# A change to a kernel

A Trainium2 kernel in Tile. Each change is traced through the code before it is run; then its result is given, and at the end why.

## The inputs

From the reference program:

~~~python
D_MODEL = 1024
BATCH = 1
SEQ = 256
DEPTH = 2
N_MIXERS = 2
HEAD_DIM = 128
GDN_HEADS = D_MODEL // HEAD_DIM
GDN_CONV = 4
GDN_CHUNK = 64
NSA_Q_HEADS = D_MODEL // HEAD_DIM
NSA_KV_HEADS = NSA_Q_HEADS // 4
CMP_LEN = 32
CMP_STRIDE = 16
SLC_BLOCK = 64
SLC_TOPK = 16
WINDOW = 512
NSA_Q_BLOCK = 64
MEM_TOKENS = 256
MEM_HEADS = 4
NUM_BUCKETS = 32
MAX_DISTANCE = 128
D_FF = ((8 * D_MODEL // 3 + 255) // 256) * 256
FFN_CONV = 3
MEM_WIDTH = MEM_HEADS * HEAD_DIM
MIX_WIDTH = D_MODEL + MEM_WIDTH
GDN_COLS = 4 * GDN_HEADS * HEAD_DIM + 2 * GDN_HEADS
NSA_KV_WIDTH = NSA_KV_HEADS * HEAD_DIM
NSA_COLS = NSA_Q_HEADS * HEAD_DIM + 6 * NSA_KV_WIDTH + 3 * NSA_Q_HEADS
N_GDN = (DEPTH + 1) // 2
N_NSA = DEPTH // 2
EPS = 1e-6
GRID_W = 64
CTX_LEN = 256
HEAD_DIM_2 = 64
ATTN_WIDTH = D_MODEL // 2
N_Q_HEADS = ATTN_WIDTH // HEAD_DIM_2
N_KV_HEADS = 2
Q_GROUP = N_Q_HEADS // N_KV_HEADS
KV_WIDTH = N_KV_HEADS * HEAD_DIM_2
ATTN_SCALE = HEAD_DIM_2 ** -0.5
Q_BLOCK = 128
N_MOD = 9
def setup_inputs(seed=0):
    out = dict(first_inputs(seed))
    for name, value in second_inputs(seed + 1).items():
        if name != "x":
            out[name + "_2"] = value
    return out
def setup_inputs(seed=0):
    import zlib
    import numpy as np
    out = dict(_drawn_inputs(seed))
    spreads = {}
    factors = {'norm_mix_w': 3.047,
     'norm_ffn_w': 2.767,
     'mem_norm_w': 8.0,
     'gdn_norm_w': 4.857,
     'nsa_cmp_pos_k': 8.0,
     'nsa_cmp_pos_v': 10.825,
     'ffn_conv_b': 4.04,
     'ctx_2': 5.216,
     'b_mod_2': 3.765,
     'qk_norm_g_2': 8.0,
     'pool_scale_2': 5.241,
     'v_norm_g_2': 5.536,
     'b_sp_2': 5.444,
     'rel_bias': 2.908}
    for name, (base, spread) in spreads.items():
        noise = np.random.default_rng([zlib.crc32(name.encode()), seed]).standard_normal(out[name].shape)
        drawn = base * np.exp(spread * noise) if base else spread * noise
        out[name] = __import__('jax').numpy.asarray(drawn.astype(out[name].dtype))
    for name, factor in factors.items():
        out[name] = (out[name] * factor).astype(out[name].dtype)
    return out
~~~

## The kernel

This version passes the check below. Parts that the changes do not touch are left out, as marked.

~~~python
import math
from contextlib import ExitStack, nullcontext
from itertools import chain
import numpy as np
import concourse.bass as bass
import concourse.tile as tile
from concourse import mybir
from concourse._compat import with_exitstack
F32 = mybir.dt.float32
F32R = mybir.dt.float32r
BF16 = mybir.dt.bfloat16
AF = mybir.ActivationFunctionType
OP = mybir.AluOpType
AX = mybir.AxisListType
P = 128
D = 1024
S = 256
KD = D // P
DFF = 2816
NFC = DFF // 256
EPS = 1e-6
NEG = -1.0e30
C_ID, C_TRIU, C_FLIP, C_MASK, C_ROPE, C_POOL = 0, 128, 256, 384, 544, 800
C_END = C_POOL + 2048
# ... lines 25 to 40 left out
    ss = np.stack([-si, si], 2).reshape(S, 64)
# ... lines 42 to 58 left out
def bc(ap, dim, n):
    return ap.unsqueeze(dim).to_broadcast([*ap.shape[:dim], n, *ap.shape[dim:]])
def view(ap, shape):
    names = "abcd"[:len(shape)]
    return ap.rearrange(f"p ({' '.join(names)}) -> p {' '.join(names)}", **dict(zip(names[1:], shape[1:])))
def interleave(gens, width):
    gens, live = list(gens), []
    while gens or live:
        while gens and len(live) < width:
            live.append(gens.pop(0))
        for g in list(live):
            if next(g, live) is live:
                live.remove(g)
def play(gens):
    for g in gens:
        next(g, None)
def pipeline(items, first, second, ahead):
    done = []
    for i in range(len(items) + ahead):
        if i < len(items):
            done.append(first(*items[i]))
        if i >= ahead:
            second(*items[i - ahead], done[i - ahead])
class Cols:
    def __init__(self, hi, lo):
        self.hi, self.lo = hi, lo
        self.rest = []
    def finish(self):
        while self.rest:
            self.rest.pop(0)()
    def k(self, k, sl=slice(None)):
        if sl.start != 0:
            self.finish()
        return self.hi[k // 4][:, k % 4, sl], self.lo[k // 4][:, k % 4, sl]
class Ahead:
    def __init__(self, load):
        self.load, self.w = load, None
    def start(self):
        if self.w is None:
            self.w = self.load()
        return self.w
class Net:
    def __init__(self, ctx, tc, a, out):
        self.ctx, self.tc, self.nc, self.a, self.out = ctx, tc, tc.nc, a, out
        pool = lambda name, **k: ctx.enter_context(tc.tile_pool(name=name, **k))
        self.cst = pool("cst", bufs=1)
        self.wp = pool("wp", bufs=3)
        self.pg = pool("pg", bufs=20)
        self.scp = pool("scp", bufs=8)
        self.sm = pool("sm", bufs=4)
        self.mp = pool("mp", bufs=2)
        self.ps = pool("ps", bufs=8, space=bass.MemoryType.PSUM)
        self.dr = pool("dr", bufs=1, space=bass.MemoryType.DRAM)
        self.n = 0
        self.fill = None
        self.hold = None
    def page(self, name, shape=(1024,), dt=F32):
        self.n += 1
        t = self.pg.tile([P, 1024], dt, tag="pg", name=f"{name}{self.n}")
        n = int(np.prod(shape))
        return t[:, :n] if len(shape) == 1 else view(t[:, :n], shape)
    def sc(self, dt=F32):
        self.n += 1
        return self.scp.tile([P, 512], dt, tag="sc", name=f"sc{self.n}")
    def small(self, tag, n, bufs=None):
        self.n += 1
        return self.sm.tile([P, n], F32, tag=tag, name=f"{tag}{self.n}", bufs=bufs)
    def bank(self, tag="ps"):
        self.n += 1
        return self.ps.tile([P, 512], F32, tag=tag, bufs=7 if tag == "ps" else 1, name=f"{tag}{self.n}")
    def cols(self, name):
        mk = lambda s: [self.page(name + s, (4, S), F32R) for _ in range(2)]
        return Cols(mk("h"), mk("l"))
    def first_constants(self):
        nc = self.nc
        self.c3 = self.cst.tile([P, 384], F32, name="c3")
# ... lines 135 to 138 left out
        self.pick = self.cst.tile([P, 34], F32, name="pick")
        nc.vector.memset(self.pick, 0.0)
        nc.vector.memset(self.pick[:, 1::2], 1.0)
        self.mhalf = self.cst.tile([P, 16], F32, name="mhalf")
        nc.vector.memset(self.mhalf, -0.5)
        self.phalf = self.cst.tile([P, 4], F32, name="phalf")
        nc.vector.memset(self.phalf, 0.5)
        self.vec = self.cst.tile([P, 512], F32, name="vec")
        self.vcol = {}
        self.vectors([("norm_mix_w", 16)], 3 * P + 88)
    def vectors(self, group, c0):
# ... lines 150 to 152 left out
        for name, n in group:
            if name[-1] in "01" and name.startswith("ffn_conv"):
                src = a[name[:-1]][int(name[-1])]
            else:
                src = a[name]
            nc.sync.dma_start(t[r:r + n], src.flatten().rearrange("(r c) -> r c", c=P))
# ... lines 159 to 163 left out
    def constants(self):
        nc = self.nc
        nc.sync.dma_start(self.c3[:, 128:384], self.a["cst"][:, 128:384])
        self.eye4 = self.cst.tile([P, 32], F32, name="eye4")
        nc.vector.tensor_reduce(self.eye4, self.ident.rearrange("p (j b) -> p b j", j=4), axis=AX.X, op=OP.add)
        self.ones = self.cst.tile([P, 4], F32, name="ones")
# ... lines 170 to 178 left out
    def v(self, name, o, n):
        c = self.vcol[name] + o
        return self.vec[:, c:c + n]
    def bcast(self, vec, out):
        self.nc.sync.dma_start(out, vec.unsqueeze(0).to_broadcast([P, vec.shape[0]]))
        return out
    def w(self, src, shape, pages=False):
        self.n += 1
        kk, n = shape
        raw = self.wp.tile([P, 2048], F32, tag="raw", name=f"raw{self.n}")[:, :kk * n]
        rv = view(raw, shape)
        srcs = src if isinstance(src, list) else [src]
        q = P // len(srcs)
        for i, x in enumerate(srcs):
# ... lines 193 to 195 left out
        else:
            hi, lo = (self.wp.tile([P, 2048], F32R, tag=f"w{x}", name=f"w{x}{self.n}")[:, :kk * n] for x in "hl")
            hi, lo = ([x[:, i * kk * n // 2:(i + 1) * kk * n // 2] for i in range(2)] for x in (hi, lo))
        m = kk * n // 2
        for i in range(2):
            rh = raw[:, i * m:(i + 1) * m]
            with self.held():
                self.nc.scalar.activation(hi[i], rh, AF.Copy)
            for j in range(2):
# ... lines 205 to 208 left out
    def wk(self, w, k, sl=slice(None)):
        return w[k][0][:, sl], w[k][1][:, sl]
    def split(self, hi, lo, src):
        self.nc.scalar.activation(hi, src, AF.Copy)
        self.nc.vector.tensor_tensor(lo, src, hi.bitcast(F32), op=OP.subtract)
    def held(self):
        return nullcontext() if self.hold is None else self.tc.issue_after(self.hold)
    def mm(self, *a, **k):
        self.last = self.nc.tensor.matmul(*a, **k).ins
    def tr(self, *a, **k):
        self.last = self.nc.tensor.transpose(*a, **k).ins
    def step(self, n=1):
        if self.fill is not None:
            with self.tc.issue_after(self.last):
                for _ in range(n):
                    next(self.fill, None)
    def steps(self):
        while True:
            self.step()
            yield
    def mm3(self, out, l, r, start, stop):
        mm = self.mm
        mm(out, l[0], r[0], start=start, stop=False)
        mm(out, l[0], r[1], start=False, stop=False)
        mm(out, l[1], r[0], start=False, stop=stop)
    def rstd(self, ss, n, scale, tag):
        r = self.small(tag, n)
        self.nc.vector.tensor_scalar(r, ss, scale, EPS, op0=OP.mult, op1=OP.add)
        self.nc.gpsimd.tensor_tensor(r, r, self.mhalf[:, :n], op=OP.pow)
        return r
    def sumsq(self, x):
        ss = self.small("ss", 2)
        for c in range(2):
            self.nc.scalar.activation(self.sc(BF16), x[:, c * 512:(c + 1) * 512], AF.Square, scale=1.0 / 32,
                                      accum_out=ss[:, c:c + 1])
        return ss
    def sumsq4(self, x, out):
        junk = self.sc()
        for i in range(4):
            self.nc.scalar.activation(junk[:, i * P:(i + 1) * P], x[:, i * P:(i + 1) * P], AF.Square,
                                      accum_out=out[:, i:i + 1])
    def row_rstd(self, ss):
        r = self.small("rr", 1)
        self.nc.vector.tensor_scalar(r, ss[:, 0:1], ss[:, 1:2], EPS, op0=OP.add, op1=OP.add)
        self.nc.gpsimd.tensor_tensor(r, r, self.mhalf[:, :1], op=OP.pow)
        return r
    def norm_t(self, x, t, outs, ss=None, later=False):
        nc = self.nc
        r = self.row_rstd(self.sumsq(x) if ss is None else ss)
        tok = slice(t * P, (t + 1) * P)
        xn = [self.sc() for _ in range(2)]
        nc.vector.tensor_scalar(xn[0], x[:, :512], r, None, op0=OP.mult)
        nc.scalar.activation(xn[1], x[:, 512:], AF.Copy, scale=r)
        if later:
            outs[0][2].rest.append(lambda: self.norm_cols(xn, tok, outs))
        else:
            self.norm_cols(xn, tok, outs)
    def norm_cols(self, xn, tok, outs):
        nc = self.nc
        for b in range(2):
            ps = view(self.transpose4([xn[b][:, k * P:(k + 1) * P] for k in range(4)]), (4, P))
            for gain, shift, o in outs:
                tmp = view(self.sc(), (4, P))
                for i in range(4):
                    k = 4 * b + i
                    g, f = gain[:, k:k + 1], 0.0 if shift is None else shift[:, k:k + 1]
                    if b == 0:
                        nc.vector.tensor_scalar(tmp[:, i], ps[:, i], g, f, op0=OP.mult, op1=OP.add)
                    else:
                        nc.scalar.activation(tmp[:, i], ps[:, i], AF.Identity, scale=g, bias=f)
                    if i % 2:
                        j = slice(i - 1, i + 1)
                        self.split(o.hi[b][:, j, tok], o.lo[b][:, j, tok], tmp[:, j])
    def transpose4(self, ins):
        ps = self.bank()
        for i, x in enumerate(ins):
            r, c = x.shape
            self.tr(ps[:c, i * P:i * P + r], x, self.ident[:r, :r])
        return ps
    def wcols(self, src, c0, n, pages=False):
        return self.w(src[:, c0:c0 + n].rearrange("(k p) c -> p k c", p=P), [KD, n], pages)
    def ws(self, w, h, f, out):
        sl = slice(f * P, (f + 1) * P)
        for k in range(KD):
            self.mm3(out, self.wk(w, k, sl), h.k(k), k == 0, k == KD - 1)
    def xs(self, w, h, t, out):
        sl = slice(t * P, (t + 1) * P)
        for k in range(KD):
            self.mm3(out, h.k(k, sl), w[k], k == 0, k == KD - 1)
    def feature_steps(self, src, c0, n, h, consume):
        for g in range(n // 256):
            w = self.wcols(src, c0 + g * 256, 256)
            ps = self.bank()
            for f in range(2):
                self.ws(w, h, f, ps[:, f * S:(f + 1) * S])
                if f:
                    consume(2 * g, ps)
                yield
    def feature_rows(self, *args):
        for _ in self.feature_steps(*args):
            pass
    def w512(self, src, c0, pages=False):
        return [self.w(src[q * 512:(q + 1) * 512, c0:c0 + 512].rearrange("(k p) c -> p k c", p=P), [4, 512], pages)
                for q in range(2)]
    def token_steps(self, src, c0, h, consume, w=None, halves=False):
        w = self.w512(src, c0) if w is None else w
        for t in range(2):
            ps = self.bank()
            for k in range(KD):
                self.mm3(ps, h.k(k, slice(t * P, (t + 1) * P)), w[k // 4][k % 4], k == 0, k == KD - 1)
                if halves and k == 3:
                    yield
            consume(t, ps)
            yield
    def token_rows(self, *args):
        for _ in self.token_steps(*args):
            pass
# ... lines 326 to 347 left out
    def down(self, *args, **kwargs):
        for _ in self.down_steps(*args, **kwargs):
            pass
    def down_steps(self, nk, wsrc, lhs, done, streams=1, ahead=None, between={}, steps=()):
        acc = {}
        pend = []
        def half(i, w, hs, t, s, c):
            h = hs[s][t]
            for k in range(2):
                cs = slice(c * 512, (c + 1) * 512)
                self.mm3(acc[s, t][c], (h[0][:, k], h[1][:, k]), self.wk(w, k, cs),
                         i == 0 and k == 0, i == nk - 1 and k == 1)
        def run(i, w, hs, t):
            for s in range(streams):
                if i == 0:
                    acc[s, t] = [self.bank("fill" if s and t and c else "ps") for c in range(2)]
                for c in range(2):
                    half(i, w, hs, t, s, c)
                    yield
        for i in range(nk):
            w = self.w(wsrc(i), [2, D], i == nk - 1)
            hs = [lhs(s, i) for s in range(streams)]
            yield from run(i, w, hs, 0)
            if i in steps:
                self.step()
            pend.append((i, w, hs))
            if i in between:
                between[i]()
            if 0 < i < nk - 2:
                yield from run(*pend.pop(0), 1)
            if ahead is not None and i == nk - 3:
                ahead.start()
        done(0, 0, acc[0, 0])
        for s in range(streams):
            for c in range(2):
                for p in pend:
                    half(*p, 1, s, c)
                    yield
            if s == 0:
                done(0, 1, acc[0, 1])
        self.late = [lambda s=s, t=t: done(s, t, acc[s, t]) for s in range(1, streams) for t in range(2)]
    def rows2(self, i, wsrc):
        return wsrc[i * 256:(i + 1) * 256].rearrange("(k p) c -> p k c", p=P)
    def ffn_ahead(self, w_up):
        return Ahead(lambda: [self.wcols(w_up, DFF + g * 256, 256, True) for g in range(2)])
    def ffn(self, hs, w_up, w_down, done, conv=None, first=None, ahead=None, between={}, middle=None, steps=()):
        nc = self.nc
        n = len(hs)
        pages = [self.page("hid") for _ in range((n * NFC + 1) // 2)]
        hid = [[pages[(s * NFC + g) // 2][:, (s * NFC + g) % 2 * 512:][:, :512] for g in range(NFC)] for s in range(n)]
        early, turns = {}, []
        if n == 1:
            w = first.start()
            vb = [self.bank() for _ in range(2)]
            for t in range(2):
# ... lines 403 to 405 left out
                if not t:
                    self.step()
                    hs[0].finish()
                    self.step()
                else:
                    turns.pop(0)()
                row = self.sc()
                nc.scalar.activation(row, ps, AF.Copy)
                def turn(t=t, row=row):
                    for g in range(2):
                        for f in range(2):
                            self.tr(vb[g][:, f * S + t * P:f * S + (t + 1) * P],
                                    row[:, (2 * g + f) * P:(2 * g + f + 1) * P], self.ident)
                turns.append(turn)
            early = {0: vb[0], 1: vb[1]}
        for g in range(NFC):
            if g in between:
                with self.tc.issue_after(self.last):
                    between[g]()
            gates, vals, w = [None] * n, [None] * n, [None] * 2
            order = [(half, s) for half in range(2) for s in reversed(range(n))]
            if g == 0:
                order.sort(key=lambda x: -x[1])
            for half, s in order:
                if half and g in early:
                    vals[0] = early[g]
                    continue
                if w[half] is None:
                    w[half] = self.wcols(w_up, half * DFF + g * 256, 256)
                ps = self.bank()
                for f in range(2):
                    self.ws(w[half], hs[s], f, ps[:, f * S:(f + 1) * S])
                    if turns:
                        turns.pop(0)()
                    if g in steps:
                        self.step()
                if half:
                    vals[s] = ps
                    continue
                y = gates[s] = self.sc()
                if conv is None:
                    nc.scalar.activation(y, ps, AF.Silu)
                    continue
                cw, cb = conv
                for f in range(2):
                    tap = lambda j: self.v(cw, j * 22 + 2 * g + f, 1)
                    p_, y_ = ps[:, f * S:(f + 1) * S], y[:, f * S:(f + 1) * S]
                    nc.scalar.activation(y_, p_, AF.Identity, scale=tap(2), bias=self.v(cb, 2 * g + f, 1))
                    for j in (1, 0):
                        d = 2 - j
                        nc.vector.scalar_tensor_tensor(y_[:, d:], p_[:, :S - d], tap(j), y_[:, d:],
                                                       op0=OP.mult, op1=OP.add)
                nc.scalar.activation(y, y, AF.Silu)
            for s in range(n):
                nc.vector.tensor_tensor(hid[s][g], vals[s], gates[s], op=OP.mult)
        def lhs(s, i):
            hi, lo = self.sc(F32R), self.sc(F32R)
            self.split(hi, lo, hid[s][i])
            hi, lo = view(hi, (2, S)), view(lo, (2, S))
            return [(hi[:, :, t * P:(t + 1) * P], lo[:, :, t * P:(t + 1) * P]) for t in range(2)]
        if middle is not None:
            middle()
        self.down(NFC, lambda i: self.rows2(i, w_down), lhs, done, n, ahead)
    def mem_norm(self, layer):
        h = self.cols("mem")
        for t in range(2):
            m = self.page("m")
            self.nc.sync.dma_start(m, self.a["mem"][0, t * P:(t + 1) * P])
            self.norm_t(m, t, [(self.v("mem_norm_w", layer * 8, 8), None, h)], None, True)
        return h
    def mem_kv(self, layer, h):
        nc = self.nc
        km, vm = self.page("km", (4, S)), self.page("vm", (2, 512))
        src = self.a["mem_w_kv"][layer]
        keys = self.feature_steps(src, 0, 512, h,
                                  lambda f0, ps: nc.scalar.activation(km[:, f0:f0 + 2], view(ps, (2, S)), AF.Copy))
        def steps():
            yield from keys
            yield from self.token_steps(src, 512, h, lambda t, ps: nc.scalar.activation(vm[:, t], ps, AF.Copy))
        return (km, vm), steps()
    def mem_attend(self, qm, kv):
        nc = self.nc
# ... lines 488 to 507 left out
    def softmax(self, s):
        nc = self.nc
        _, a, n = s.shape
        mx, sm = self.small("mx", 8), self.small("smx", 8)
        nc.vector.tensor_reduce(mx[:, :a], s, axis=AX.X, op=OP.max, negate=True)
        p = view(self.sc(), (a, n))
        for i in range(a):
            nc.scalar.activation(p[:, i], s[:, i], AF.Exp, bias=mx[:, i:i + 1], accum_out=sm[:, i:i + 1])
        nc.vector.reciprocal(sm[:, :a], sm[:, :a])
        for i in range(a):
            nc.vector.tensor_scalar(p[:, i], p[:, i], sm[:, i:i + 1], None, op0=OP.mult)
        return p
    def gdn(self, h, first):
# ... lines 521 to 524 left out
        G = 4
# ... lines 526 to 529 left out
        def zgate(c, w=None, halves=False):
            z.append(self.page("z", (2, 512)))
            return self.token_steps(src, 3 * D + c * 512, h, lambda t, ps: nc.scalar.activation(
                z[c][:, t], ps, AF.Silu), w, halves)
# ... lines 534 to 559 left out
        def decays():
            ps = self.bank()
            mm(ps[:, 0:16], self.triu, g, start=True, stop=True)
            mm(ps[:, 16:32], self.ones[:, 0:1].to_broadcast([P, P]), g, start=True, stop=True)
            nc.vector.tensor_copy(gc, ps[:, 0:16])
            tt(kd, ps[:, 16:32], gc, op=OP.subtract)
            nc.scalar.activation(kd, kd, AF.Exp)
            nc.scalar.activation(egc, gc, AF.Exp)
            ts(negc, egc, -1.0, None, op0=OP.mult)
        def conv_steps(j, nm):
            dst = [self.page(nm, (8, P)) for _ in range(2)]
            def conv(f0, ps):
                y = self.sc()
                for f in range(2):
                    tap = lambda i: self.v("gdn_conv_w", i * 24 + j * 8 + f0 + f, 1)
                    p_, y_ = ps[:, f * S:(f + 1) * S], y[:, f * S:(f + 1) * S]
                    nc.scalar.activation(y_, p_, AF.Copy, scale=tap(3))
                    for i in (2, 1, 0):
                        d = 3 - i
                        stt(y_[:, d:], p_[:, :S - d], tap(i), y_[:, d:], op0=OP.mult, op1=OP.add)
                for n in range(2):
                    nc.scalar.activation(dst[n][:, f0:f0 + 2], view(y, (2, S))[:, :, n * P:(n + 1) * P], AF.Silu)
# ... lines 582 to 584 left out
        LT, AT = {}, {}
# ... lines 586 to 623 left out
        def levels():
            two = [self.mp.tile([P, 2048], F32, tag="mraw", name=f"lev{i}") for i in range(2)]
            T, L, V = (two[0][:, i * 512:(i + 1) * 512] for i in range(3))
# ... lines 627 to 629 left out
            Q = [slice(32 * b, 32 * b + 32) for b in range(4)]
# ... lines 631 to 635 left out
            def masked(lev):
                m = ms[:, lev % 2]
                tt(heads(m), heads(L), bc(mask[:, lev * 32:(lev + 1) * 32], 1, 16), op=OP.mult)
                return m
# ... lines 640 to 731 left out
        KD_, NKV, U = flat(kT[0]), [flat(x) for x in vT], LT
# ... lines 733 to 799 left out
    def nsa_load(self):
        nc, a = self.nc, self.a
        tab, hot = self.rows = self.page("tab"), self.page("hot")
        nc.vector.memset(tab[0:33, 0:8], NEG)
        nc.sync.dma_start(tab[0:32, 0:8], a["rel_bias"])
        nc.sync.dma_start(hot[:33, :512], a["onehot"])
    def nsa_bias(self):
# ... lines 807 to 812 left out
        scratch = self.dr.tile([8, 512], F32, name="rev")
        nc.sync.dma_start(scratch, hot[:8, 512:])
        self.rows = []
# ... lines 816 to 820 left out
    def nsa_flip(self, i):
        o = self.page("bias")
        for j in range(2):
            sl = slice(j * 512, (j + 1) * 512)
            ps = self.bank()
            self.mm(ps, self.flip, self.rows[i][:, sl], start=True, stop=True)
            self.nc.scalar.activation(o[:, sl], ps, AF.Copy)
        self.bias.append(view(o, (8, P)))
    def compress(self, kc, pos, w1, w2, feature_major, o):
# ... lines 830 to 839 left out
        for hf in range(2):
            self.n += 1
            raw = view(self.wp.tile([P, 2048], F32, tag="raw", name=f"raw{self.n}")[:, :2048], (16, P))
# ... lines 843 to 854 left out
        hid = self.sc()[:, :30]
# ... lines 856 to 865 left out
    def nsa_ahead(self):
        return Ahead(lambda: [self.wcols(self.a["nsa_w_in"][0], c0, 256, True) for c0 in (1792, 2304)])
    def nsa(self, h, first):
# ... lines 869 to 900 left out
        gates, qm = self.tail_rows(src, 2560, 24, h)
        gates = gates.rearrange("p t c -> p (t c)")
        nc.scalar.activation(gates, gates, AF.Exp, scale=-1.0)
        ts(gates, gates, 1.0, None, op0=OP.add)
        nc.vector.reciprocal(gates, gates)
        gates = view(gates, (2, 8, 3))
        bias = self.bias
        qT = [self.page("q", (4, S)) for _ in range(2)]
        def queries(g):
            return self.feature_steps(src, g * 512, 512, h, lambda f0, ps: nc.scalar.activation(
                qT[g][:, f0:f0 + 2], two(ps), AF.Copy, scale=P ** -0.5))
        mix = [None, None]
        def unit(t, g):
# ... lines 914 to 973 left out
            for j in range(2):
                for k in range(t + 1):
# ... lines 976 to 978 left out
                    if first:
                        po = self.bank()
                    mm(po, *pend, start=first, stop=False)
                    pend, first = (vt[:, j, k, g * P:(g + 1) * P], pt), False
                    yield
            mm(po, *pend, start=False, stop=True)
            self.split(mix[t][0][:, hs], mix[t][1][:, hs], view(po, (4, P)))
        for _ in queries(0):
# ... lines 987 to 991 left out
        return mix, mo, {i: lambda x=x: play(x) for i, x in enumerate(
            [[C, m2, m3, C], [m2, m3, C, E], [m3, E], [E, E, E, E, E]])}
    def mixed(self, layer, mix, mo, done, ahead, between={}):
        order = (4, 5, 0, 1, 2, 3)
        def lhs(s, i):
            i = order[i]
            if i < 4:
                return [(m[0][:, 2 * i:2 * i + 2], m[1][:, 2 * i:2 * i + 2]) for m in mix]
            j = 2 * i - 8
            return [(m[:, 0, j:j + 2], m[:, 1, j:j + 2]) for m in mo]
        self.down(6, lambda i: self.rows2(order[i], self.a["w_out"][layer]), lhs, done, 1, ahead, between)
    def residual(self, rows, then, gates=None, scale=1.0):
        nc = self.nc
        def done(s, t, banks):
            ss = self.small("ss", 2)
            for c in range(2):
                cs = slice(c * 512, (c + 1) * 512)
                x = rows[s][t][:, cs]
                if gates is None:
                    nc.vector.tensor_tensor(x, x, banks[c], op=OP.add)
                else:
                    tmp = self.sc()
                    nc.vector.tensor_tensor(tmp, banks[c], gates[s][:, cs], op=OP.mult)
                    nc.vector.scalar_tensor_tensor(x, tmp, scale, x, op0=OP.mult, op1=OP.add)
                nc.scalar.activation(self.sc(BF16), x, AF.Square, scale=1.0 / 32, accum_out=ss[:, c:c + 1])
            then(s, t, ss)
        return done
    def norm_after(self, x, mods, gates=None, scale=1.0):
        out = []
        def then(s, t, ss):
            if not out:
                out.append(self.cols("h"))
            self.norm_t(x[t], t, [(*mods(), out[0])], ss, t == 1)
        return out, self.residual([x], then, gates, scale)
    def block1(self):
        nc, a = self.nc, self.a
        self.x = [self.cst.tile([P, D], F32, name=f"x{t}") for t in range(2)]
        x = self.x
        load = lambda t: nc.sync.dma_start(x[t], a["x"][0, t * P:(t + 1) * P])
        load(0)
        self.first_constants()
        first = Ahead(lambda: self.w512(a["gdn_w_in"][0], 3 * D))
        first.start()
        load(1)
        h = self.cols("h")
        for t in range(2):
            self.norm_t(x[t], t, [(self.v("norm_mix_w", 0, 8), None, h)], None, t == 1)
        def norm_to(name, o):
            return self.norm_after(x, lambda: (self.v(name, o, 8), None))
        mix, mo, rest = self.gdn(h, first)
        self.fill = self.mod_rows(0, range(1))
        f0, f1 = (self.ffn_ahead(a["ffn_w_up"][i]) for i in range(2))
        h, done = norm_to("norm_ffn_w", 0)
        self.mixed(0, mix, mo, done, f0, rest)
        h2, done = norm_to("norm_mix_w", 8)
        n0 = self.nsa_ahead()
        self.ffn(h, a["ffn_w_up"][0], a["ffn_w_down"][0], done, ("ffn_conv_w0", "ffn_conv_b0"), f0, n0,
                 {0: self.nsa_load, 3: self.nsa_bias, **{6 + i: lambda i=i: self.nsa_flip(i) for i in range(3)}})
        mix, mo, rest = self.nsa(h2[0], n0)
        h, done = norm_to("norm_ffn_w", 8)
        self.mixed(1, mix, mo, done, f1, rest)
        fin = self.bcast(a["final_norm_w"], self.page("fin"))
        out = []
        def final(s, t, ss):
            r = self.row_rstd(ss)
            nc.vector.scalar_tensor_tensor(x[t], x[t], r, fin, op0=OP.mult, op1=OP.mult)
            if not out:
                out.append(self.cols("h"))
            self.norm_t(x[t], t, [(*self.mods(0, 0, 0), out[0])], None, t == 1)
        self.ffn(h, a["ffn_w_up"][1], a["ffn_w_down"][1], self.residual([x], final), ("ffn_conv_w1", "ffn_conv_b1"), f1, None,
                 {0: self.ctx_load, 2: lambda: self.ctx_rows(0), 4: lambda: self.hc.finish(), 5: lambda: self.ctx_rows(1),
                  7: lambda: self.hc.finish()})
        self.h = out[0]
        self.fill = chain(self.mod_sums(0, range(2, 9)), self.mod_sums(1, range(2)))
    def mod_init(self):
        nc = self.nc
        self.cc = self.cst.tile([P, KD, 32], F32, name="cc")
        cv = self.cc.rearrange("p k (r j) -> p k r j", j=2)
        for j, n in enumerate(("c_2", "c_ctx_2")):
            nc.scalar.activation(cv[:, :, :, j], bc(self.v(n, 0, 8), 2, 16), AF.Silu)
        self.modd = [self.dr.tile([2, 9 * D], F32, name=f"mod{i}") for i in range(2)]
        self.modc = [self.cst.tile([P, 2 - i, 72], F32, name=f"modc{i}") for i in range(2)]
    def mod_rows(self, layer, groups):
        nc, a = self.nc, self.a
        w = a["w_mod_2"][layer]
        blocks = [(g, 4 if g < 4 else 2, k0) for g in groups for k0 in range(0, KD, 1 if g < 4 else 2)]
        raws = []
        def load():
            g, nb, k0 = blocks[len(raws)]
            self.n += 1
            kk = 4 // nb
            raws.append(view(self.mp.tile([P, 2048], F32, tag="mraw", name=f"mraw{self.n}"), (kk, nb * 512)))
            nc.sync.dma_start(raws[-1], w[k0 * P:(k0 + kk) * P, g * 2048:g * 2048 + nb * 512].rearrange(
                "(k p) c -> p k c", p=P))
        load()
        for n, (g, nb, k0) in enumerate(blocks):
            if n + 1 < len(blocks):
                load()
            if k0 == 0:
                ps = self.bank("fill")
            kk = 4 // nb
            for k in range(kk):
# ... lines 1094 to 1096 left out
            if k0 + kk == KD:
                yield from self.mod_out(layer, ps, range(2 * g, 2 * g + nb // 2), 512)
            else:
                yield
    def mod_sums(self, layer, js):
# ... lines 1102 to 1105 left out
        def load():
            j, k0 = blocks[len(raws)]
            self.n += 1
            raws.append(view(self.mp.tile([P, 2048], F32, tag="mraw", name=f"mraw{self.n}"), (2, D)))
            nc.sync.dma_start(raws[-1], w[k0 * P:(k0 + 2) * P, j * D:(j + 1) * D].rearrange("(k p) c -> p k c", p=P))
        load()
        for n, (j, k0) in enumerate(blocks):
            if n + 1 < len(blocks):
                load()
            if k0 == 0:
                self.n += 1
                sums = [self.page("sum")]
                if layer == 0 and j < 5:
                    sums.append(self.mp.tile([P, D], F32, tag="sum", bufs=1, name=f"sum{self.n}"))
            for k in range(2):
                for i, x in enumerate(sums):
                    c = self.cc[:, k0 + k, i:i + 1]
                    if k0 + k == 0:
                        nc.vector.tensor_scalar(x, raws[n][:, k], c, None, op0=OP.mult)
                    else:
                        nc.vector.scalar_tensor_tensor(x, raws[n][:, k], c, x, op0=OP.mult, op1=OP.add)
                if k or len(sums) > 1:
                    yield
            if k0 + 2 < KD:
                continue
            ps = self.bank("fill")
            for i, x in enumerate(sums):
                for b in range(4):
                    self.mm(ps[32 * b:32 * b + 32, :256], self.pick[:, 1 - i:33 - i],
                            x[:, b * 256:(b + 1) * 256], start=i == 0, stop=i == len(sums) - 1,
                            tile_position=(0, 32 * b))
            yield from self.mod_out(layer, ps, (j,), 256)
    def mod_out(self, layer, ps, js, n):
        nc = self.nc
        bm = self.a["b_mod_2"][layer]
# ... lines 1141 to 1143 left out
        m = self.mp.tile([P, 512], F32, tag="mb", name=f"mb{self.n}")[:np_, :n]
# ... lines 1145 to 1149 left out
        yield
        ps = self.bank("fill")
        for i in range(ni):
            self.tr(ps[:, i * P:i * P + np_], m[:, i * P:(i + 1) * P], self.ident[:np_, :np_])
# ... lines 1154 to 1161 left out
        yield
    def mods(self, layer, j, c=0):
        o = self.modc[layer][:, c]
        return o[:, (3 * j + 1) * 8:(3 * j + 2) * 8], o[:, 3 * j * 8:(3 * j + 1) * 8]
    def gate(self, layer, j, c=0):
        return self.bcast(self.modd[layer][c, j * D:(j + 1) * D], self.page("gate"))
    def gates2(self):
        g = self.mp.tile([P, 2 * D], F32, tag="mraw", name="gates2")
        return [self.bcast(self.modd[0][c, 2 * D:3 * D], g[:, c * D:(c + 1) * D]) for c in range(2)]
    def mixer_a(self, hs, first, out):
# ... lines 1172 to 1197 left out
        def head_scale(x, n):
            sq = view(self.sc()[:, :n * 64], (n, 64))
            ss = self.small("mx", 8)[:, :n]
            o = view(self.sc()[:, :n * 64], (n, 64))
            nc.scalar.activation(sq, x, AF.Square)
            nc.vector.tensor_reduce(ss, sq, axis=AX.X, op=OP.add)
            r = self.rstd(ss, n, 1.0 / 64, "rso")
            tt(o, x, bc(r, 2, 64), op=OP.mult)
            return o
        def rotate(x, n, t, j, out):
            o, y = (view(self.sc()[:, :n * 64], (n, 64)) for _ in range(2))
            hv = lambda z: z.rearrange("p n (r b d) -> p n r b d", r=2, b=2)
            sv = tab[:, t, j, 1].rearrange("p (r b d) -> p r b d", r=2, b=2)
            for r in range(2):
                for b in range(2):
                    tt(hv(y)[:, :, r, b], hv(x)[:, :, r, 1 - b], bc(sv[:, r, b], 1, n), op=OP.mult)
            nc.gpsimd.tensor_tensor(o, x, bc(tab[:, t, j, 0], 1, n), op=OP.mult)
            tt(out, o, y, op=OP.add)
        def queries(t, ps):
            x = head_scale(view(ps, (8, 64)), 8)
            q2 = q2s[:, t]
            rotate(x, 8, t, 0, q2.rearrange("p (i j d) -> p j i d", j=2, d=64))
            return q2
        def put_queries(t, q2):
            tp = self.transpose4([q2[:, i * P:(i + 1) * P] for i in range(4)])
            nc.scalar.activation(qT[:, :, t * P:(t + 1) * P], view(tp, (4, P)), AF.Copy, scale=0.125)
        def keys_in(s, t):
            ps = self.bank()
            self.xs(wkv, hs[1 - s], t, ps[:, :S])
            return ps
        def keys(s, t, ps):
            nc.scalar.activation(vt[:, 2 * s + t], ps[:, 128:256], AF.Copy)
            x = head_scale(view(ps[:, :P], (2, 64)), 2)
            k = kr[:, s, t]
            if s:
                rotate(x, 2, t, 1, view(k, (2, 64)))
            else:
                tt(view(k, (2, 64)), x, bc(gq[:, 1], 1, 2), op=OP.mult)
            return k
        def put_keys(s, ks):
            tp = self.transpose4(ks)
            nc.vector.tensor_copy(kT[:, s * S:(s + 1) * S], tp[:, :S])
        def rows(w, t):
            ps = self.bank()
            for k in range(KD):
                self.mm3(ps, h.k(k, slice(t * P, (t + 1) * P)), w[k // 4][k % 4], k == 0, k == KD - 1)
            return ps
# ... lines 1245 to 1263 left out
        self.fill = chain(self.mod_rows(1, (3,)), self.mod_sums(1, range(2, 6)), self.mod_rows(1, (4,)))
        mix = [[self.page("mix", (8, P), F32R) for _ in range(2)] for _ in range(2)]
        hold = []
        def pooled(g):
            ps = self.bank()
            for k in range(2):
                mm(ps[:, :S], pl[:, k, g * P:(g + 1) * P], avg[k][:, g], start=k == 0, stop=k == 1)
            m = self.sc()
            hold.append(nc.scalar.activation(m[:, :S], ps[:, :S], AF.Copy).ins)
            return m
        def pool_out(g, m):
            ps = self.bank()
            mm(ps[:, :S], pw[:, g * P:(g + 1) * P], m[:, :S], start=True, stop=True)
            sc = self.v("pool_scale_2", g, 1)
            for t in range(2):
                hi, lo, p_ = mix[t][0][:, 4 + g], mix[t][1][:, 4 + g], ps[:, t * P:(t + 1) * P]
                nc.scalar.activation(hi, p_, AF.Copy, scale=sc)
                nc.vector.scalar_tensor_tensor(lo, p_, sc, hi.bitcast(F32), op0=OP.mult, op1=OP.subtract)
# ... lines 1282 to 1322 left out
        A, B, C, E, F, G, H, I = (attend(t, i) for t in range(2) for i in range(4))
# ... lines 1324 to 1327 left out
    def mixer_c(self, h, first):
        nc, a = self.nc, self.a
        mm = self.mm
        src = a["w_in_c_2"][0]
        mix = [[self.page("mix", (8, P), F32R) for _ in range(2)] for _ in range(2)]
        v = [self.page("v") for _ in range(2)]
        for c in range(2):
            rows = self.token_steps(src, D + c * 512, h, lambda t, ps: nc.scalar.activation(
                v[t][:, c * 512:(c + 1) * 512], ps, AF.Gelu_apprx_tanh), None if c else first.start())
            next(rows)
            if not c:
                self.step()
                h.finish()
                self.step()
            play([rows])
        wsT, bsp = self.wsT, self.bsp
        for t in range(2):
            r = self.row_rstd(self.sumsq(v[t]))
            nc.vector.tensor_scalar(v[t], v[t], r, None, op0=OP.mult)
        def mul(f0, ps):
            u = self.sc()
            nc.scalar.activation(u, ps, AF.Gelu_apprx_tanh)
            ps = self.bank()
            for f in range(2):
                for t in range(2):
                    mm(ps[:, t * S + f * P:t * S + (f + 1) * P], v[t][:, (f0 + f) * P:(f0 + f + 1) * P],
                       wsT[:, f0 + f], start=True, stop=True)
            m = self.sc()
            for f in range(2):
                pv = lambda x: view(x, (2, 2, P))[:, :, f]
                nc.vector.scalar_tensor_tensor(pv(m), pv(ps), self.v("v_norm_g_2", f0 + f, 1),
                                               bc(bsp[:, (f0 + f) * P:(f0 + f + 1) * P], 1, 2),
                                               op0=OP.mult, op1=OP.add)
            for t in range(2):
                mt = view(m, (2, 2, P))[:, t]
                nc.vector.tensor_tensor(mt, mt, view(u, (2, 2, P))[:, :, t], op=OP.mult)
                self.split(mix[t][0][:, f0:f0 + 2], mix[t][1][:, f0:f0 + 2], mt)
        self.feature_rows(src, 0, D, h, mul)
        return mix
    def mixer_c_load(self):
        self.wsp = self.page("ws", (8, P))
        self.nc.sync.dma_start(self.wsp, self.a["w_sp_2"][0].rearrange("g p q -> p g q"))
        self.bsp = self.bcast(self.a["b_sp_2"][0].flatten(), self.page("bsp"))
    def mixer_c_consts(self):
        nc, ws = self.nc, self.wsp
        self.wsT = self.page("wsT", (8, P))
        for g in range(2):
            tp = self.transpose4([ws[:, 4 * g + i] for i in range(4)])
            nc.scalar.activation(self.wsT[:, 4 * g:4 * g + 4], view(tp, (4, P)), AF.Copy)
    def ctx_load(self):
        self.step(99)
        ctx = self.mp.tile([P, 2 * D], F32, tag="mraw", name="ctx")
        self.ctxt = [ctx[:, t * D:(t + 1) * D] for t in range(2)]
        for t in range(2):
            self.nc.sync.dma_start(self.ctxt[t], self.a["ctx_2"][0, t * P:(t + 1) * P])
    def ctx_rows(self, t):
        if t == 0:
            self.hc = self.cols("hc")
        self.norm_t(self.ctxt[t], t, [(*self.mods(0, 0, 1), self.hc)], None, True)
    def block2(self):
        nc, a = self.nc, self.a
        x = self.x
        rows, gates = [x], []
        outs = []
        def then0(s, t, ss):
            if len(outs) == s:
                outs.append(self.cols("h"))
            self.norm_t(rows[s][t], t, [(*self.mods(0, 1, s), outs[s])], ss, s == 1 or t == 1)
        def norm_to(gate, scale, mods):
            return self.norm_after(x, lambda: self.mods(*mods), [self.gate(*gate)], scale)
        ma = Ahead(lambda: self.w512(a["w_in_a_2"][0], 0, True))
        def middle():
            self.step(99)
            self.ctx_load()
            rows.append(self.ctxt)
            gates.extend(self.gates2())
        self.ffn([self.h, self.hc], a["ffn_w13_2"][0, 0], a["ffn_w2_2"][0, 0],
                 self.residual(rows, then0, gates, 0.5), None, None, ma, {}, middle, range(0, NFC))
        wo = a["w_out_a_2"][0]
        lhs = lambda mix, i: [(m[0][:, 2 * i:2 * i + 2], m[1][:, 2 * i:2 * i + 2]) for m in mix]
        def wsrc(i):
            i = (i + 2) % 4
            if i < 2:
                return [wo[(4 * j + 2 * i) * 64:(4 * j + 2 * i + 2) * 64].rearrange("(k p) c -> p k c", p=64)
                        for j in range(2)]
            return self.rows2(i, wo)
        up, dn = a["ffn_w13_2"], a["ffn_w2_2"]
        f01, f10, f11 = (self.ffn_ahead(w) for w in (up[0, 1], up[1, 0], up[1, 1]))
        mc = Ahead(lambda: self.w512(a["w_in_c_2"][0], D, True))
        h, done = norm_to((0, 5), 1.0, (0, 2))
        self.mixer_a(outs, ma, lambda mix: self.down_steps(4, wsrc, lambda s, i: lhs(mix, (i + 2) % 4), done, 1, f01, steps=range(4)))
        h2, done = norm_to((0, 8), 0.5, (1, 0))
        self.ffn(h, up[0, 1], dn[0, 1], done, None, f01, f10, steps=range(2, 5))
        h, done = norm_to((1, 2), 0.5, (1, 1))
        self.ffn(h2, up[1, 0], dn[1, 0], done, None, f10, mc, steps=range(1, 4), between={2: self.mixer_c_load, 5: self.mixer_c_consts})
        mix = self.mixer_c(h[0], mc)
        h, done = norm_to((1, 5), 1.0, (1, 2))
        self.down(4, lambda i: self.rows2(i, a["w_out_c_2"][0]), lambda s, i: lhs(mix, i), done, 1, f11)
        def store(s, t, ss):
            for c in range(2):
                cs = slice(c * 512, (c + 1) * 512)
                nc.sync.dma_start(self.out[0, t * P:(t + 1) * P, cs], x[t][:, cs])
        last = []
        def middle():
            self.step(99)
            last.append(self.gate(1, 8))
        self.ffn(h, up[1, 1], dn[1, 1], self.residual([x], store, last, 0.5), None, f11, middle=middle)
_INS = ['x', 'mem', 'rel_bias', 'norm_mix_w', 'norm_ffn_w', 'final_norm_w', 'mem_norm_w', 'mem_w_kv', 'w_out',
        'gdn_w_in', 'gdn_conv_w', 'gdn_a_log', 'gdn_dt_bias', 'gdn_norm_w', 'nsa_w_in', 'nsa_cmp_pos_k',
# ... lines 1437 to 1441 left out
def network(ctx, tc, a, out):
    net = Net(ctx, tc, a, out)
    net.block1()
    net.block2()
def arrays_of(inputs):
    arrays = {f"in_{n}_dram": np.ascontiguousarray(inputs[n]) for n in _INS}
    arrays["in_cst_dram"], arrays["in_onehot_dram"] = shape_constants()
    return arrays
def build(arrays):
    import concourse.bacc as _bacc
    nc = _bacc.Bacc("TRN2", target_bir_lowering=False, num_devices=1)
    a = {}
    for name, v in arrays.items():
        a[name[3:-5]] = nc.dram_tensor(name, v.shape, mybir.dt.from_np(v.dtype), kind="ExternalInput").ap()
    out = nc.dram_tensor("out_0_dram", (1, S, D), F32, kind="ExternalOutput").ap()
    with tile.TileContext(nc) as tc:
        network(tc, a, out)
    return nc
def kernel(**inputs):
    from concourse.bass_utils import run_bass_kernel_spmd as _run
    arrays = arrays_of(inputs)
    nc = build(arrays)
    r = _run(nc, [arrays], core_ids=[0])
    return r.results[0]["out_0_dram"]
~~~

## The check

Each version is built for the chip and then run in the instruction-level simulator with its race detector on. The run must end, and the outputs must be finite and agree with the reference within bounds. A version can fail by a data race, a semaphore race, a deadlock, NaN or inf, wrong values, a read of memory that it has not written, or a refusal by the build. The simulator fills memory that was never written with NaN and refuses most reads of bytes that still belong to an earlier tile. Tile gives a tile its slot at its first write; tiles of one tag take their slots in the order in which the code first writes them, while other ready work may be reordered; a deadlock over slots is found when the kernel is built.

## Change 1, to the kernel above

~~~diff
--- before.py
+++ after.py
@@ -1128,6 +1128,7 @@
                     yield
             if k0 + 2 < KD:
                 continue
+            yield
             ps = self.bank("fill")
             for i, x in enumerate(sums):
                 for b in range(4):
~~~

### Trace

1. The single hunk adds one `yield` in `mod_sums`, after the last k-block of each `j` and before `ps = self.bank("fill")`. No shape, operand or instruction changes. What moves is the position in the program of the pick matmuls, of `mod_out`, and of the following `sum` page. Touched are tag `fill` (1 bank), tag `pg` (20 slots), `mraw` (2), `sum` (1), `mb` (2), and the points at which `modd` and `modc` are written.

2. Yield count. With two sums (layer 0, j = 2, 3, 4), four blocks give 8 yields. With one sum they give 4, since `if k or len(sums) > 1` passes only for k = 1. `mod_out` shows two yields (its body is partly left out). So a `j` costs 10 or 6 steps before, 11 or 7 after.

3. Does the first chain still end in time? Before: 3·10 + 4·6 + 2·6 = 66. After: 75. The first ffn of `block2` steps 4·2 = 8 times per g over 11 groups, 88 in all, and `middle` adds `self.step(99)`. The chain is drained before `gates2()` reads `modd` and before `then0` reads `mods(0, 1, s)`. Closed by `self.step(99)`.

4. Does the fill bank collide with the two-stream `down`? There, `self.bank("fill" if s and t and c else "ps")` is taken after `middle()`, so every earlier fill bank already has its readers in the program. Within the chain, each `bank("fill")` follows the readers of the previous one. During the new pause no fill bank is held by that `j`.

5. Page slots in that ffn. `self.h` and `self.hc` hold 4 + 4 pages, `hid` has (22+1)//2 = 11, one `sum` is live: 20 of 20. Before, the chain ended at step 66, in g = 8, with 10 hid pages written at most. Now it ends at step 75, in g = 9, whose end writes hid page 10 (index 20). The last sum page is first written around step 69, in g = 8, with 8 + 10 others; even beside all 11 the total is 20. Its readers are issued by generator steps that need no new page, so no cycle arises. `fin` has its last reader in `final`, and ctx sits in `mraw`.

6. `mraw`: at each block only raws n and n+1 exist, and raw n has been read when the pause comes. `ctx_load` takes its slot after `step(99)`. The second sum, with bufs=1, is rewritten for the next `j` only after the matmuls have read it. Both hold.

7. The mixer_a chain is never drained before intermediate reads, so it needs counting. `mod_rows(1, (3,))`: 7 + 2 = 9 steps. `mod_sums(1, range(2, 6))`: 24 before, 28 after. Then 5 for group 4. Call M the steps taken inside mixer_a's own attention (attend is partly left out). Visible: 4 from `steps=range(4)`; next ffn 2 + 3·4 = 14; next 2 + 2 + 4 + 4 = 12 (g = 1 skips its early half); mixer_c 2.

8. Deadlines after the change. `self.gate(1, 2)` needs j = 2 in `modd`: step 9 + 6 = 15, against M + 18. `mods(1, 1)` needs j = 4 transposed: 9 + 21 = 30, against M + 30. `self.gate(1, 5)` needs j = 5 stored: about 9 + 21 + 6 = 36 (32 before), against M + 32. So this last one needs M of at least 4.

9. Is M at least 4? The calls are in left-out lines. `steps()` exists as an endless generator for interleaving, the fill is assigned right before eight `attend` units, and `pooled` and `attend` leave TensorE gaps there. A handful of steps is likely, not shown. With M below 4, `gate(1, 5)` would read DRAM never written.

10. Later page pressure with a sum held across a `down`: at mc's start, hid 6, gate 1, wsT and bsp 2, mc 8, sum 1 = 18. In mixer_c before `mix` is written: h 4, v 2, mc 8, two constants, sum 1 = 17. Both are under 20. mixer_a's own pages are partly left out.

11. Tile derives the dependencies of the moved matmuls and DMAs from their tiles, so the shift alone opens no race. Values are unchanged, since each accumulation group still runs unbroken in its bank. The riskiest access is the DRAM read in `self.gate(1, 5)`, closed only if mixer_a takes a few steps. The first chain is closed by `self.step(99)`. The forecast is a pass, with an unwritten read as the leading alternative.

Verdict before the run: it passes the check (chance of passing: 80 in 100).

### Result

The version produced NaN or inf.

~~~text
NonfiniteError: mod1_294 has 131072 nan elements, 100%
~~~

## Trying a fix

Steps 8 and 9 found it: `mod1_294` is likely `modd[1]`, and 131072 = 128·1024 is one broadcast gate read, `gate(1, 5)`. Its 36 steps exceed M + 32, so M is below 4. Adding g = 4 to the `f10` ffn's `steps` supplies the four missing ones.

~~~diff
--- before.py
+++ after.py
@@ -1421,5 +1421,5 @@
         self.ffn(h, up[0, 1], dn[0, 1], done, None, f01, f10, steps=range(2, 5))
         h, done = norm_to((1, 2), 0.5, (1, 1))
-        self.ffn(h2, up[1, 0], dn[1, 0], done, None, f10, mc, steps=range(1, 4), between={2: self.mixer_c_load, 5: self.mixer_c_consts})
+        self.ffn(h2, up[1, 0], dn[1, 0], done, None, f10, mc, steps=range(1, 5), between={2: self.mixer_c_load, 5: self.mixer_c_consts})
         mix = self.mixer_c(h[0], mc)
         h, done = norm_to((1, 5), 1.0, (1, 2))
~~~

Four added pauses precede the store of j = 5, and g = 4 adds four steps before `gate(1, 5)`, so the margin of the passing kernel returns whatever M is. `mods(1, 1)` gains four steps against three pauses; `gate(1, 2)` keeps 15 against M + 18. The j = 5 sum still lies across the `down`, as in step 10, at 18 of 20 pages. A slot conflict in left-out lines is the remaining risk, and a small one. Chance of passing: 91 in 100.

The patched version passed the check.

The pass confirms that the four steps of g = 4 cure the late read; a chip was not used. It also narrows the read to one: the added steps come after `gate(1, 2)` has been traced, and `self.step(99)` runs before `gate(1, 8)`, which leaves `gate(1, 5)`. "M is below 4" and "the four missing ones" rest on a guess at `mod_out`'s left-out lines: with the store before its first yield the shortfall is 4 − M, four only for M = 0. "The j = 5 sum still lies across the `down`" holds only for M below 2. The extra `yield` stays; the deadline remains one of counting.

## Why change 1 failed

Tile orders a read only behind writes already traced. So the fill generator must reach a row's store before `gate` is called, and nothing in the code enforces that for `gate(1, 5)`; the rule comes from the code and the message. What protected row 5 before the change was the count alone: 9 + 18 + 5 = 32 steps, if the store comes before `mod_out`'s first yield, against at least 32 taken. A chip would be harmed too, since by program order the gate load precedes the row's write and would take old DRAM contents (not run).

The trace in hindsight. Step 9 went wrong. Step 8 had both decisive numbers, and step 9 then assumed M of at least 4: "A handful of steps is likely, not shown". The evidence offered, an endless `steps()` generator and `attend` units, shows no call.

The printed code gave a better hint. With the store placed as above, the old need was exactly 32 and the visible supply exactly 32, with `steps=range(2, 5)`, `range(1, 4)` and `range(4)` set by hand. Such an equality leaves no slack in the printed calls, so four more yields before row 5's store should have made the unwritten read the leading forecast. The four steps that the patched version adds make up for these four yields, whatever M is.

Step 11 rests its forecast on that assumption, although it names `self.gate(1, 5)` as the riskiest access.

Step 5 has a slip: at step 69, in g = 8, the hid pages already written are 0 to 3 and 5 to 9, nine rather than ten. Its total of 20 as an upper bound stands.

To carry over. When a change to a yield or to a step call alters the pace of a background generator driven by a fixed number of steps, count the steps up to each store and compare them with the steps taken before each traced read. Where old need and visible supply are equal, treat the slack as zero unless further step calls are shown.
